# A change to a kernel

A Trainium2 kernel in raw Bass. Each change is traced through the code before it is run; then its result is given, and at the end why.

## The inputs

From the reference program:

~~~python
D_MODEL = 1024
BATCH = 1
SEQ = 512
DEPTH = 1
CHUNK = 64
MIX_WIDTH = D_MODEL
LRU_WIDTH = MIX_WIDTH // 2
ATT_WIDTH = MIX_WIDTH - LRU_WIDTH
LRU_BLOCKS = 8
LRU_BLOCK_W = LRU_WIDTH // LRU_BLOCKS
CONV_W = 4
LRU_C = 8.0
ATT_HEADS = 8
ATT_HEAD_DIM = ATT_WIDTH // ATT_HEADS
Q_BLOCK = 128
D_FF = -(-8 * D_MODEL // (3 * 256)) * 256
IN_COLS = 2 * LRU_WIDTH + 3 * ATT_WIDTH
EPS = 1e-6
GRID_W = 64
HEAD_DIM = 64
NA_HEADS = 8
NA_KH_MAX = 8
NA_KW = 16
NA_QBLK = 16
NA_BAND = 2 * NA_KW
NA_W = NA_HEADS * HEAD_DIM
GQA_HEADS = 8
GQA_KV_HEADS = 2
GQA_QBLK = 128
ROPE_THETA = 10000.0
GQA_Q_W = GQA_HEADS * HEAD_DIM
GQA_KV_W = GQA_KV_HEADS * HEAD_DIM
MEM_TOKENS = 256
MEM_HEADS = 4
MEM_HEAD_DIM = 128
MEM_W = MEM_HEADS * MEM_HEAD_DIM
N_BRANCH = 3
BRANCH_WIDTH = 512
GATE_W = N_BRANCH * D_MODEL
IN_W = 3 * NA_W + GQA_Q_W + 2 * GQA_KV_W + MEM_W + GATE_W
N_EXPERTS = 16
EC_CAPACITY_FACTOR = 2
D_FF_EXPERT = 1024
LN_EPS = 1e-5
RMS_EPS = 1e-6
NEG_INF = -1e30
def setup_inputs(seed=0):
    out = dict(first_inputs(seed))
    for name, value in second_inputs(seed + 1).items():
        if name != "x":
            out[name + "_2"] = value
    return out
def setup_inputs(seed=0):
    import zlib
    import numpy as np
    out = dict(_drawn_inputs(seed))
    spreads = {}
    factors = {'b_rg': 8.0,
     'b_ig': 8.0,
     'b_gate_2': 8.0,
     'na_rpb_2': 28.167,
     'gqa_q_gain_2': 8.0,
     'gqa_k_gain_2': 8.0,
     'ln2_b_2': 2.751}
    for name, (base, spread) in spreads.items():
        noise = np.random.default_rng([zlib.crc32(name.encode()), seed]).standard_normal(out[name].shape)
        drawn = base * np.exp(spread * noise) if base else spread * noise
        out[name] = __import__('jax').numpy.asarray(drawn.astype(out[name].dtype))
    for name, factor in factors.items():
        out[name] = (out[name] * factor).astype(out[name].dtype)
    return out
~~~

## The kernel

This version passes the check below. Parts that the changes do not touch are left out, as marked.

~~~python
from contextlib import ExitStack
import numpy as np
import concourse.bass as bass
from concourse import mybir
P = 128
S = 512
D = 1024
KT = D // P
TT = S // P
UC = 256
DFF = 2816
E = 16
# ... lines 13 to 21 left out
ALPHA = 2.0 ** 0.25
# ... lines 23 to 28 left out
AX = mybir.AxisListType.X
C_ID, C_LT, C_NEG, C_NAM, C_ONE, C_TC = 0, 128, 256, 384, 480, 608
C_EPS6, C_EPS5, C_COS, C_SIN, C_IOTA = 612, 613, 614, 742, 870
C_N1 = C_IOTA
# ... lines 33 to 38 stand in the diff
                 dh=None, dl=None, nf=0, T=TT, k0=0, cols=UC, scale=None, perm=False, f32=False, const=1.0, n0=0,
                 d=0, grow=None, rows=None,
                 att=None, h=0, half=0, n=0, hs=(), qt=(), nkt=(), a=None):
        self.kind, self.counts, self.after, self.kw, self.dst, self.src = kind, counts, after, kw, dst, src
        self.u, self.w, self.c0, self.K, self.mode, self.evac = u, w, c0, K, mode, evac
        self.nt, self.row0, self.who, self.r0 = nt, row0, who, r0
        self.dh, self.dl, self.nf, self.T, self.scale = dh, dl, nf, T, scale
        self.perm, self.f32, self.const, self.n0 = perm, f32, const, n0
        self.d, self.grow, self.rows = d, grow, rows
        self.k0, self.cols = k0, cols
# ... lines 49 to 51 left out
def number(plan):
    at = {}
    for st in plan:
        st.at = dict(at)
        for s, n in st.counts.items():
            at[s] = at.get(s, 0) + n
        st.end = dict(at)
    return at
def build(nc, x, w_in, w_out, w_ffn_in, w_ffn_out, mem, w_in2, w_memkv, w_branch, w_out2, w_router,
# ... lines 61 to 63 left out
    def at(name, kb, shape, dt=F32):
        return nc.alloc_sbuf_tensor_at(name, shape, dt, offset=base + int(kb * 1024), align_bytes=32)
    def sem(name):
        return ctx.enter_context(nc.semaphore(name))
    XH = at("XH", 0, [P, KT, S], F32R)
    XL = at("XL", 16, [P, KT, S], F32R)
# ... lines 70 to 75 left out
    XN = at("XN", 64, [P, TT, D])
# ... lines 77 to 98 left out
    RAW = at("RAW", R0, [P, 2, KT * UC])
# ... lines 100 to 103 left out
    KTT = at("KTT", R0 + 24, [P, 4, S])
# ... lines 105 to 113 left out
    GFIN = at("GFIN", R0 + 24, [P, D])
    LN1R = at("LN1R", 8, [P, 2, D])
    RES = at("RES", 64, [P, TT, D])
    LGP = at("LGP", 32, [P, S])
    SEL = at("SEL", 34, [P, E])
    LNC = at("LNC", 180.9375, [P, 2, KT])
    GT = [at(f"GT{i}", kb, [P, 2, 2, S]) for i, kb in enumerate((72, 88, R0 + 40))]
    MG = at("MG", R0 + 48, [P, KT, S])
    X = at("X", 160.5, [P, TT, D])
# ... lines 123 to 129 stand in the diff
    PB = at("PB", 189.5, [P, 2, 2, S])
    SN = PB[:, :, :, M:]
    PT = at("PT", 197.5, [P, 4, 256])
    KVT = at("KVT", 201.5, [P, TT, 256])
# ... lines 134 to 149 left out
    YHM = at("YHM", 40, [P, D], F32R)
# ... lines 151 to 158 left out
    LN2R = at("LN2R", 0, [P, 2, D])
# ... lines 160 to 165 left out
    X2H = at("X2H", 64, [P, TT, D], F32R)
    X2L = at("X2L", 80, [P, TT, D], F32R)
    ps = [ctx.enter_context(nc.psum_tensor(f"bank{i}", [P, 512], F32)) for i in range(8)]
    LIN, SB, TR, PV = ps[0:3], ps[3:5], ps[5:7], ps[7]
    TXB = [TR[0], TR[1], SB[0], SB[1]]
# ... lines 171 to 173 left out
    TX8 = [TR[0], TR[1], SB[0], SB[1], LIN[1], LIN[2], LIN[0], TR[0]]
    ones = CST[:, C_ONE:C_ONE + P]
    def vec(c, n=1):
# ... lines 177 to 183 stand in the diff
    x_in = [sem(f"x_in{t}") for t in range(TT)]
    consts_in, vec_in, mem_in, rows_in, b48_in, xre_in, out_in, bd_in, bd0, moe_in = (
        sem(n) for n in "consts_in vec_in mem_in rows_in b48_in xre_in out_in bd_in bd0 moe_in".split())
    xd = nc.dram_tensor("x_saved", (S, D), F32, kind="Internal").ap().rearrange("(t p) d -> p t d", p=P)
    win_rpb = nc.dram_tensor("win_rpb", (16, 120, 48), F32, kind="Internal").ap()
    win_in = sem("win_in")
# ... lines 190 to 195 stand in the diff
        if v > 0:
            e.wait_ge(s[name], v)
    plan = []
    units, results, txs = [], [], []
    narrow = []
    lin_of, prev_of = [], []
    def add(kind, counts, **kw):
        st = Step(kind, counts, **kw)
        plan.append(st)
        return st
    def unit(w, c0, K, mode, evac, dst=None, src="x", nt=S, row0=0, k0=0, split=0, **kw):
        nres = {"F": 2, "T": nt // 256, "wide": TT}[mode]
        sh = []
        for r in range(nres):
            if evac == "ffn":
                sh.append("act" if r == 0 else "dve")
            elif evac in ("accX", "mixX", "branch"):
                sh.append("dve")
            elif evac in ("gate", "naq", "scaled"):
                sh.append("act")
            else:
                sh.append("act" if (r + len(units)) % 2 else "dve")
        counts = dict(w_hi=1, w_lo=1, res=nres, evA=sh.count("act"), evD=sh.count("dve"))
        if evac == "ffn":
            counts.update(act_hi=1, act_lo=1)
        if split:
            counts.update(res=split, evA=sh[:split].count("act"), evD=sh[:split].count("dve"))
        st = add("unit", counts, u=len(units), w=w, c0=c0, K=K, mode=mode, evac=evac, dst=dst, src=src,
                 nt=nt, row0=row0, who=sh, r0=len(results), k0=k0, cols=512 if mode == "wide" else UC, kw=kw)
        units.append(st)
        take_banks(st)
        st.now = range(split or nres)
        return st
    def rest(st, now=None):
        now = now or range(len(st.now), len(st.who))
        sh = [st.who[r] for r in now]
        more = add("rest", dict(res=len(sh), evA=sh.count("act"), evD=sh.count("dve")), a=st)
        more.now = now
        return more
    def in_two(*args, first=1, **kw):
        made = []
        return [lambda: made.append(unit(*args, split=first, **kw)), lambda: rest(made[0])]
    def in_parts(*args, parts, **kw):
        made = []
# ... lines 240 to 248 left out
    def tx(src, dh, dl, nf, T, scale=None, perm=False, f32=False, const=1.0, **kw):
        st = add("tx", dict(tx_ps=nf, tx_hi=nf, tx_lo=0 if f32 else nf), src=src, dh=dh, dl=dl, nf=nf,
                 T=T, scale=scale, perm=perm, f32=f32, const=const, n0=len(txs), kw=kw)
        txs.extend([st] * nf)
        return st
    def rms(src, dst, d, grow=None, **kw):
        return add("rms", dict(sd=TT, rc=TT, nrm=TT), src=src, dst=dst, d=d, grow=grow, kw=kw)
# ... lines 256 to 297 left out
    win, win2 = w_in[0], w_in2[0]
    def memk(j):
        return lambda: unit(w_memkv[0], UC * j, KT, "F", "copy", dst=lambda r: MKT[:, 2 * j + r, :], src="m", nt=M)
# ... lines 301 to 303 left out
    rms(X, XN, D, ready=x_in)
    tx(XN, XH, XL, KT, TT, scale=V_GMIX, feeds="x", by_token=True)
# ... lines 306 to 322 left out
    def made(args, kw, now):
# ... lines 324 to 328 left out
    def vals(j, now=True):
        return made((win, 2048 + UC * j, KT, "T", "copy"),
                    dict(dst=lambda r: VT[:, 2 * r:2 * r + 2, UC * j:UC * j + UC]), now)
    qkv, keyed = [], []
    add("ahead", {}, u=len(units) + 1)
    add("lroot", dict(lsq=2, lin=1), after=lgu)
    queries(0)
    add("ahead", {}, u=len(units) + 1)
    add("lscan", dict(lrec=1))
    keyed.append(keys(0))
    qkv.append(vals(0))
    add("sigset", {})
    def norm_sum():
        st = add("lnorm", dict(res=1, evA=1, lrs=1), after=qkv[1], who=["act"], r0=len(results))
        take_banks(st)
    def out_half(j, h, unit=unit, **kw):
        return unit(w_out[0], 512 * j, 4, "wide", "accX", src=("xl", "ya")[h], row0=512 * h, part=h, **kw)
    def halves(part):
        return in_two(*part[0], **part[1])
    q1, k1, v1 = (halves(f(1, False)) for f in (queries, keys, vals))
# ... lines 349 to 355 stand in the diff
    add("asum", dict(ass=1, asq=1, arc=1, rat=1), after=stick_last)
    add("gains", {})
    for j in range(2):
        out_half(j, 1)
    rms(X, XN, D, after=plan[-1])
    memv(0)()
    tx(XN, XH, XL, KT, TT, scale=V_GFFN, feeds="x")
    for f0, nf in ((0, 8), (8, 8), (16, 6)):
        for f in range(f0, f0 + nf):
# ... lines 365 to 380 stand in the diff
        return (win2, 2304 + UC * j, KT, "F", "scaled"), dict(dst=lambda r: QM[:, 2 * j + r, :], scale=float(P) ** -0.5)
    def gate_home(g, j):
        return MG[:, 2 * j:2 * j + 2, :] if g == 0 else GT[(2 * g + j // 2 - 2) % 3][:, j % 2, :, :]
    def gate(g, j):
        return (win2, 2816 + D * g + UC * j, KT, "F", "gate"), dict(g=g, j=j)
    def branch(g, j):
        return (w_branch[0, g], UC * j, 4, "F", "branch"), dict(src=f"y{g}", g=g, j=j)
    def whole(part):
        args, kw = part
        return unit(*args, **kw)
    def pieces_of(*parts):
        return [f for args, kw in parts for f in in_two(*args, **kw)]
    bands = []
    def na_band():
# ... lines 395 to 410 stand in the diff
    na_band()
    na_band()
    na_band()
    na_band()
    small = pieces_of(nav(1), nak(1), naq(1), *(gate(0, j) for j in range(4)), gate(1, 0), gate(1, 1))
# ... lines 416 to 420 left out
    gqm_parts = pieces_of(gqm(0))
    tx(GQT, QG, None, 4, TT, f32=True, const=0.125, loose=True)
    gqm_parts[0]()
    gq = tx(KVT, KG, None, 2, TT, f32=True, twice=True, loose=True)
    gqm_parts[1]()
    small = pieces_of(gqm(1), branch(0, 0), gate(1, 2), branch(0, 1), gate(1, 3), branch(0, 2), gate(2, 0),
                      branch(0, 3), gate(2, 1))
    gl = attention("gqa", 4, 4, {i: [f] for i, f in enumerate(small)}, lambda i: gq)
    b0_last = units[-1]
# ... lines 430 to 446 left out
    for k0 in (0, 4):
        for j in range(2):
            unit(w_out2[0], 512 * j, 4, "wide", "accX" if k0 else "mixX", k0=k0, row0=P * k0,
                 later=KT - k0 - 4)
# ... lines 451 to 456 left out
    for st, r in results:
# ... lines 458 to 462 left out
    for st in txs:
# ... lines 464 to 468 left out
    def bank_free(e, st, n):
        if prev_of[n] is not None:
            evacuated(e, prev_of[n])
        if lin_of[n] == 2:
            wait(e, "e_ab", st.at)
            wait(e, "mx", st.at)
            wait(e, "p", st.at)
    class Chain:
        def __init__(self, e, name):
            self.e, self.s, self.n = e, sem(name), 0
# ... lines 479 to 508 left out
    def score_bank_free(e, a, j):
# ... lines 510 to 514 left out
        if q is not None:
            b = atts[q // 2]
            name = {"stick": "e_ab", "na": "mx"}.get(b.att)
            if name:
                e.wait_ge(s[name], b.at.get(name, 0) + q % 2 + 1)
# ... lines 520 to 558 left out
    ring_in = [sem(f"ring_in{i}") for i in range(RS)]
    once_in = {n: sem(f"once_in{n}") for n in ONCE}
    used_half = sem("used_half")
    row1_ps, spread1, row_ps, spread, resid, whole = (sem(n) for n in "row1_ps spread1 row_ps spread resid whole".split())
    (used, oht, ssr, gth, xsc, su, hm, tp, hc, yh, yl, sct, acc) = (
        sem(n) for n in "used oht ssr gth xsc su hm tp hc yh yl sct acc".split())
    GU = [LIN[0], LIN[1], LIN[2], PV]
    YB = [[LIN[2], PV] if g % 2 else SB for g in range(E // 2)]
    FB = [LIN[0:2], [LIN[2], PV], TR, SB]
# ... lines 568 to 580 left out
    LAST = E // 2 - 1
    FIN = (0, 2, 3, 1)
    last_in = [sem(f"last_in{h}") for h in range(2)]
    row_half, fsc, fct = sem("row_half"), sem("fsc"), sem("fct")
    def scattered_last(t, h):
        return 7 + h if t == FIN[-1] else 3 * h + FIN.index(t) + 1
    def experts_sp(sp):
# ... lines 588 to 601 left out
        wait(sp, "pv", total)
# ... lines 603 to 666 left out
    def experts_act(act, chain):
# ... lines 668 to 672 left out
        for k in range(0, KT, 2):
            act.wait_ge(s["xt_ps"], k + 1)
            A(X2T[:, k, :], TX8[k][:, :], ACT.Identity, scale=LNC[:, 0, k:k + 1],
              bias=LNC[:, 1, k:k + 1]).then_inc(s["xtA"], 1)
# ... lines 677 to 690 left out
        A(LTR[:, :], CST[:, C_LT:C_LT + P], ACT.Identity, scale=-1.0,
          bias=CST[:, C_ONE:C_ONE + 1]).then_inc(s["rtok"], 1)
        A(ONR[:, :], ones, ACT.Copy).then_inc(s["rtok"], 1)
        def outputs(g):
# ... lines 695 to 697 left out
            dst = YH7 if g == LAST else YHM
# ... lines 699 to 702 left out
        def residual_rows(q):
            act.wait_ge(row1_ps, q + 1)
            A(LN1R[:, q // 2, 512 * (q % 2):512 * (q % 2) + 512], LIN[q % 2][:, :], ACT.Copy,
              scale=ALPHA).then_inc(spread1, 1)
# ... lines 707 to 709 left out
        def tokens(p, batches):
            for d in (2 * j + i for j in batches for i in range(2)):
                act.wait_ge(gth, KT * p + d + 1)
                bank = SB[d % 2][:, 0:QE * CAP]
                A(XS[p % 2][:, d, :, :], bank.rearrange("p (e c) -> p e c", e=QE), ACT.Identity,
                  scale=LNC[:, 0, d:d + 1], bias=LNC[:, 1, d:d + 1]).then_inc(xsc, 1)
# ... lines 716 to 753 left out
        def root(t):
            act.wait_ge(s["fms"], (0, 3, 1).index(t) + 1)
            A(ST[:, 4 + t:5 + t], ST[:, 97 + 2 * t:98 + 2 * t], ACT.Sqrt,
              bias=CST[:, C_EPS5:C_EPS5 + 1]).then_inc(s["fsd"], 1)
        def scaled(t, turn):
# ... lines 759 to 777 left out
    def experts_dve(dve, chain):
        V, link = nc.vector, chain.link
# ... lines 780 to 887 left out
        def centred(t, turn):
            for h in range(2):
                c = slice(512 * h, 512 * h + 512)
                dst = FB[t][h][:, :] if t == FIN[-1] else X[:, t, c]
# ... lines 892 to 1159 left out
    def _(sp):
        for t in range(TT):
            sp.dma_start(X[:, t, :], xv[t]).then_inc(x_in[t], 16)
        for st in plan:
            if st.kind == "unit":
# ... lines 1165 to 1169 left out
                dst = RAW[:, u % 2, :K * st.cols].rearrange("p (k c) -> p k c", c=st.cols)
                if st.evac == "ffn":
                    for g in range(2):
                        src = st.w[:, g * DFF + st.c0:g * DFF + st.c0 + P].rearrange("(k p) c -> p k c", p=P)
                        sp.dma_start(dst[:, :, g * P:g * P + P], src).then_inc(raw_in[u % 2], 16)
                else:
                    src = st.w[st.row0:st.row0 + K * P, st.c0:st.c0 + st.cols].rearrange("(k p) c -> p k c", p=P)
                    for h in range(2):
                        kk = slice(h * K // 2, (h + 1) * K // 2)
                        sp.dma_start(dst[:, kk, :], src[:, kk, :]).then_inc(raw_in[u % 2], 16)
# ... lines 1180 to 1183 left out
            elif st is router:
                experts_sp(sp)
    @block.gpsimd
    def _(pool):
# ... lines 1188 to 1194 left out
                               wd[0].rearrange("(c q) i o -> q i c o", q=2)[q]).then_inc(bd_in, 16)
        pool.wait_ge(bd_in, 64)
        for q in range(16):
            pool.dma_start(win_rpb[q], bass.AP(rpb.tensor, rpb.offset + 15 - q, [[31, 120], [1, 48]])).then_inc(win_in, 16)
# ... lines 1199 to 1204 stand in the diff
        for st in plan:
            if st.kind == "gains":
# ... lines 1207 to 1213 stand in the diff
                pool.dma_start(X[:, :, :], xd).then_inc(xre_in, 16)
            elif st.kind == "band":
                wait(pool, "evA", st.at)
# ... lines 1217 to 1223 left out
            elif st.kind == "rope":
                t = st.half
                pool.wait_ge(s["rxn"], t + 1)
                rotate(nc.gpsimd, pool_chain.link, t, rope_views()[2], 1, (C_SIN, C_COS),
                       ALU.add).then_inc(s["rope_p"], 1)
            elif st is ln1:
                wait(pool, "res", st.at)
            elif st is router:
                pool.wait_ge(s["wrp"], 1)
                for t in range(TT):
                    if t == EARLY:
                        pool.wait_ge(s["af"], 1)
                    pool.wait_ge(s["x2h"], t + 1)
# ... lines 1237 to 1245 stand in the diff
                    pool.dma_start(B48[r::8, :, :, :].rearrange("p h r j -> p h (r j)"), src).then_inc(b48_in, 16)
            elif st.kind == "N":
                a, c = st.a, 24 + 2 * (st.a.n % 2)
                pool.wait_ge(s["rcp"], st.end["rcp"])
# ... lines 1250 to 1254 left out
    def _(act):
        chain = Chain(act, "act_chain")
        link = chain.link
# ... lines 1258 to 1264 stand in the diff
        def split_hi(u):
            if u >= len(units) or u in begun:
                return
            begun.add(u)
            n = units[u].K * units[u].cols
            act.wait_ge(raw_in[u % 2], 32 * (u // 2 + 1))
            if u >= 2:
                act.wait_ge(s["res"], units[u - 1].r0)
# ... lines 1273 to 1276 left out
        def evacuate(st, now):
            if st.evac == "gate" and st.kw["g"] == 1 and st.kw["j"] < 2:
                act.wait_ge(s["band1"], 16 * 4 * 4)
            if st.evac == "gate" and st.kw["g"] == 0:
                wait(act, "rope", now.at)
                wait(act, "rope_p", now.at)
                wait(act, "res", mem_last.end)
            for r in now.now:
# ... lines 1285 to 1295 left out
                elif st.evac == "gate":
                    wait(act, "evD", now.at)
                    ins = A(gate_home(st.kw["g"], st.kw["j"])[:, r, :], bank[:, :], ACT.Tanh, scale=0.5,
                            bias=vec(V_BG + 8 * st.kw["g"] + 2 * st.kw["j"] + r))
# ... lines 1300 to 1307 left out
        def pre_scores(a):
            n = a.n
            if n == 0:
                act.wait_ge(s["lrec"], 1)
            for j in range(2):
# ... lines 1313 to 1315 left out
                act.wait_ge(s["qk"], 2 * n + j + 1)
                A(SK[:, n % 2, j, :nk], score_bank(a, j)[:, :nk], ACT.Sigmoid, scale=-1.0)
                A(SE[:, n % 2, j, :nk], score_bank(a, j)[:, :nk], ACT.Sigmoid).then_inc(s["e_ab"], 1)
        def exponentials(a):
            n = a.n
            if n >= 2:
                act.wait_ge(s["tr"], n - 1)
                wait(act, "rcp", a.at, 1)
            for j in range(2):
                nk = a.nkt[j] * P
                act.wait_ge(s["mx"], a.at.get("mx", 0) + j + 1)
# ... lines 1327 to 1330 left out
        for st in plan:
# ... lines 1332 to 1337 left out
            elif k == "tx":
                for f in range(st.nf):
                    act.wait_ge(s["tx_ps"], st.n0 + f + 1)
                    src, dst = TXB[(st.n0 + f) % 4][:, :st.T * P], st.dh[:, f, :]
                    if "by_token" in st.kw:
                        src = ps[f][:, :]
                    if "norm" in st.kw:
                        src, dst = tokens_first(st, f, src, st.dh)
                    scale = st.const if st.scale is None else vec(st.scale + f)
                    A(dst, src, ACT.Copy, scale=scale).then_inc(s["tx_hi"], 1)
                    if "by_token" in st.kw and f == KT // 2 - 1:
                        half = slice(KT // 2 * UC, KT * UC)
                        A(WH[:, 0, half], RAW[:, 0, half], ACT.Copy).then_inc(s["w_hi"], 1)
            elif k == "rms" and "ready" in st.kw:
                for t in range(TT):
                    act.wait_ge(st.kw["ready"][t], 16)
                    link(A(XN[:, t, :], st.src[:, t, :], ACT.Square, accum_out=ST[:, t:t + 1]))
                    if t == 0:
                        act.wait_ge(consts_in, 32)
                    A(ST[:, 4 + t:5 + t], ST[:, t:t + 1], ACT.Sqrt, scale=1.0 / st.d, bias=eps6).then_inc(s["sd"], 1)
                split_hi(0)
# ... lines 1359 to 1364 stand in the diff
                    dump = (XN[:, t, :] if t == TT - 1 else
                            (PB[:, t, :, :] if t < 2 else PT[:, :, :]).rearrange("p a b -> p (a b)"))
                    link(A(dump, st.src[:, t, :], ACT.Square, accum_out=ST[:, t:t + 1]))
                    A(ST[:, 4 + t:5 + t], ST[:, t:t + 1], ACT.Sqrt, scale=1.0 / st.d, bias=eps6).then_inc(s["sd"], 1)
            elif k == "ln":
                for t in range(TT):
                    act.wait_ge(s["ms"], st.at.get("ms", 0) + t + 1)
                    A(ST[:, 4 + t:5 + t], ST[:, 97 + 2 * t:98 + 2 * t], ACT.Sqrt,
                      bias=CST[:, C_EPS5:C_EPS5 + 1]).then_inc(s["sd"], 1)
                    if t < TT - 1:
                        act.wait_ge(s["rc"], st.at.get("rc", 0) + t + 1)
                        A(X[:, t, :], X[:, t, :], ACT.Identity, scale=ST[:, 8 + t:9 + t],
                          bias=ST[:, 12 + t:13 + t]).then_inc(s["t1A"], 1)
                    if t < EARLY:
                        act.wait_ge(s["t1A"], t + 1)
                        A(X2H[:, t, :], X[:, t, :], ACT.Copy).then_inc(s["x2h"], 1)
            elif k == "ahead":
                split_hi(st.u)
            elif k == "lgate":
                for c in range(4):
                    for w, dst in enumerate((LR, LI)):
                        act.wait_ge(s["gmm"], 2 * c + w + 1)
                        A(dst[:, c, :], (SB, TR)[c % 2][w][:, :], ACT.Sigmoid,
                          bias=vec((V_BRG, V_BIG)[w] + c)).then_inc(s["sig"], 1)
            elif k == "lprep":
# ... lines 1390 to 1392 left out
                A(ST[:, 32:36], ST[:, 32:36], ACT.Ln, bias=one).then_inc(s["lexp"], 1)
            elif k == "ldecay":
                act.wait_ge(s["lgl"], 1)
# ... lines 1396 to 1401 left out
                ins.then_inc(s["lt"], 1)
            elif k == "lroot":
                wait(act, "evA", st.after.end)
                wait(act, "evD", st.after.end)
                A(LG[:, :, :], LG[:, :, :], ACT.Gelu_apprx_tanh).then_inc(s["lsq"], 1)
                act.wait_ge(s["lm2"], 1)
                A(LTH[:, :, :], LTH[:, :, :], ACT.Sqrt).then_inc(s["lsq"], 1)
            elif k == "lsquare":
                act.wait_ge(s["lrec"], 1)
                wait(act, "res", st.after.end)
                A(YSQ[:, :, :], YL_[:, :, :], ACT.Square).then_inc(s["ysq"], 1)
            elif k == "lnorm":
                act.wait_ge(s["res"], st.r0 + 1)
                A(ST[:, 32:36], LIN[lin_of[st.r0]][:, 0:TT], ACT.Sqrt, scale=1.0 / 512, bias=eps6).then_inc(s["evA"], 1)
                act.preload_act_table_set("sigmoid_and_others")
            elif k == "lsplit":
                wait(act, "res", st.after.end)
                for c in range(4):
                    A(XH[:, c, :], YL_[:, c, :], ACT.Copy, scale=vec(V_GLRU + c)).then_inc(s["yhi"], 1)
            elif k == "rope":
                act.wait_ge(s["rms_q"], st.half + 1)
                A(ST[:, 114:124], ST[:, 104:114], ACT.Sqrt, bias=eps6).then_inc(s["rsd_q"], 1)
# ... lines 1424 to 1429 left out
            elif k == "C":
                act.wait_ge(s["tr"], st.a.n + 1)
                if st.a.n:
                    act.wait_ge(s["pv"], st.a.n)
                for o, i in pieces(st.a, 0):
                    ins = A(o, i, ACT.Copy)
                ins.then_inc(s["ptA"], 1)
            elif k == "asum":
                act.wait_ge(s["asq"], 1)
                A(ST[:, 36:40], ST[:, 124:128], ACT.Sqrt, scale=1.0 / 512, bias=eps6).then_inc(s["arc"], 1)
            elif k == "O" and st.a.att == "stick":
                src, hi, _ = features(st.a)
                act.wait_ge(s["pv"], st.a.n + 1)
                A(SQ[:, :], src, ACT.Square).then_inc(s["sq"], 1)
                A(hi, src, ACT.Copy, scale=vec(V_GATT + st.a.h)).then_inc(s["ohi"], 1)
            elif k == "O":
                src, hi, _ = features(st.a)
                act.wait_ge(s["pv"], st.a.n + 1)
                if st.a.att == "mem":
                    wait(act, "res", b0_last.end)
                A(hi, src, ACT.Copy).then_inc(s["ohi"], 1)
            elif k == "msplit":
                wait(act, "evD", st.at)
                wait(act, "res", st.at)
                for f in range(st.n0, st.n0 + st.n):
                    A(XH[:, f, :], MG[:, f, :], ACT.Copy, scale=0.5).then_inc(s["ms_hi"], 1)
        experts_act(act, chain)
    @block.vector
    def _(dve):
        chain = Chain(dve, "dve_chain")
        link = chain.link
        V = nc.vector
        begun = set()
        def split_lo(u):
            if u >= len(units) or u in begun:
                return
            begun.add(u)
            n = units[u].K * units[u].cols
            if u == 0:
                dve.wait_ge(s["w0_hi"], 1)
                V.tensor_tensor(WL[:, 0, :n // 2], RAW[:, 0, :n // 2], WH[:, 0, :n // 2].bitcast(F32),
                                ALU.subtract).then_inc(s["w0_lo"], 1)
                return
            dve.wait_ge(s["w_hi"], u + 1)
            V.tensor_tensor(WL[:, u % 2, :n], RAW[:, u % 2, :n], WH[:, u % 2, :n].bitcast(F32),
                            ALU.subtract).then_inc(s["w_lo"], 1)
        def evacuate(st, now):
            for r in now.now:
# ... lines 1478 to 1484 left out
                if st.evac == "ffn":
# ... lines 1486 to 1489 left out
                    dve.wait_ge(s["act_hi"], st.end["act_hi"])
# ... lines 1491 to 1521 left out
                else:
                    V.tensor_copy(st.dst(r), shaped(st, bank)).then_inc(s["evD"], 1)
        def deviation(t):
            dve.wait_ge(s["sd"], ln1.at.get("sd", 0) + t + 1)
# ... lines 1526 to 1528 left out
        def weights(a):
# ... lines 1530 to 1536 left out
            for j in range(2):
                ed = SE[:, n % 2, j, nk - P:nk]
                dve.wait_ge(s["e_ab"], 2 * n + j + 1)
# ... lines 1540 to 1544 left out
            if n >= 2:
                dve.wait_ge(s["tr"], n - 1)
# ... lines 1547 to 1550 left out
        def maxima(a):
            n, v = a.n, [0, 0]
            for i in range(0 if a.att == "na" else 2, 3):
                for j in range(2):
# ... lines 1555 to 1557 left out
                    if i == (0 if a.att == "na" else 2):
                        dve.wait_ge(s["qk"], 2 * n + j + 1)
# ... lines 1560 to 1571 left out
                    else:
                        V.tensor_reduce(ST[:, 16 + c:17 + c], src, AX, ALU.max, negate=True).then_inc(s["mx"], 1)
                        continue
                    v[j] = chain.sign(ins)
        def output(a):
            n = a.n
            src, hi, lo = features(a)
            dve.wait_ge(s["ohi"], a.o.end["ohi"])
# ... lines 1580 to 1590 left out
        def rope(st):
            H = 10
            xn, t12, _ = rope_views()
            wait(dve, "evA", st.after.end)
            wait(dve, "evD", st.after.end)
            t = st.half
            if t:
                dve.wait_ge(s["rope_p"], t)
# ... lines 1599 to 1611 left out
            V.tensor_tensor(xn[:, 8:10, :], xn[:, 8:10, :],
                            vec(V_GQ + 64, 64).unsqueeze(1).to_broadcast([P, 2, 64]), ALU.mult).then_inc(s["rxn"], 1)
            dve.wait_ge(s["rxn"], t + 1)
            ins = rotate(V, link, t, t12, 0, (C_COS, C_SIN), ALU.subtract)
            ins.then_inc(s["rope"], 1)
# ... lines 1617 to 1623 stand in the diff
            elif k == "N":
                reciprocals(st)
            elif k == "tx" and not st.f32:
                for f in range(st.nf):
# ... lines 1628 to 1631 left out
                    if "norm" in st.kw:
# ... lines 1633 to 1636 left out
                    if st.scale is None:
                        ins = V.tensor_tensor(lo, src, hi, ALU.subtract)
                    else:
                        ins = V.scalar_tensor_tensor(lo, src, vec(st.scale + f), hi, ALU.mult, ALU.subtract)
                    ins.then_inc(s["tx_lo"], 1)
                    if "by_token" in st.kw and f == KT // 2 - 1:
                        half = slice(KT // 2 * UC, KT * UC)
# ... lines 1644 to 1646 left out
            elif k == "rms" and "ready" in st.kw:
                for t in range(TT):
                    dve.wait_ge(s["sd"], t + 1)
                    V.reciprocal(ST[:, 8 + t:9 + t], ST[:, 4 + t:5 + t]).then_inc(s["rc"], 1)
                    dve.wait_ge(s["rc"], t + 1)
                    V.tensor_scalar(XN[:, t, :], X[:, t, :], ST[:, 8 + t:9 + t], None, ALU.mult).then_inc(s["nrm"], 1)
                split_lo(0)
# ... lines 1654 to 1672 stand in the diff
                link(V.reciprocal(ST[:, 11:12], ST[:, 7:8]))
                V.tensor_scalar(X[:, TT - 1, :], X[:, TT - 1, :], ST[:, 102:103], ST[:, 11:12],
                                ALU.subtract, ALU.mult).then_inc(s["t1D"], 1)
                dve.wait_ge(wr_in, 16)
# ... lines 1677 to 1680 left out
            elif k == "conv":
                wait(dve, "evA", st.after.end)
                wait(dve, "evD", st.after.end)
# ... lines 1684 to 1687 left out
                last = 2 * st.half + 1
                for c in (last - 1, last):
# ... lines 1690 to 1699 left out
            elif k == "lprep":
                dve.wait_ge(s["lexp"], 1)
                link(V.tensor_tensor(ST[:, 32:36], ST[:, 32:36], ST[:, 36:40], ALU.add))
                V.tensor_scalar(ST[:, 40:44], ST[:, 32:36], 8.0, None, ALU.mult)
                V.tensor_scalar(ST[:, 44:48], ST[:, 32:36], -8.0, None, ALU.mult).then_inc(s["lgl"], 1)
            elif k == "lmul":
                dve.wait_ge(s["lt"], 1)
                link(V.tensor_tensor(TMP[:, :, :], LR[:, :, :], LR[:, :, :], ALU.mult))
                V.scalar_tensor_tensor(LTH[:, :, :], TMP[:, :, :], 1.0, LTH[:, :, :],
                                       ALU.add, ALU.mult).then_inc(s["lm2"], 1)
            elif k == "lroot":
                link(V.tensor_tensor(LI[:, :, :], LI[:, :, :], LC[:, :, :], ALU.mult))
                dve.wait_ge(s["lsq"], 2)
                V.tensor_tensor(LI[:, :, :], LI[:, :, :], LTH[:, :, :], ALU.mult).then_inc(s["lin"], 1)
            elif k == "lscan":
                dve.wait_ge(s["lin"], 1)
# ... lines 1716 to 1718 left out
                V.tensor_tensor(YL_[:, :, :], TMP[:, :, :], LG[:, :, :], ALU.mult).then_inc(s["lrec"], 1)
            elif k == "lsum":
                dve.wait_ge(s["ysq"], 1)
                link(V.tensor_tensor(YSQ[:, 0:2, :], YSQ[:, 0:2, :], YSQ[:, 2:4, :], ALU.add))
                V.tensor_tensor(YSQ[:, 0, :], YSQ[:, 0, :], YSQ[:, 1, :], ALU.add).then_inc(s["ysm"], 1)
            elif k == "lnorm":
                wait(dve, "evA", st.end)
# ... lines 1726 to 1732 left out
            elif k == "lsplit":
                for c in range(4):
                    dve.wait_ge(s["yhi"], c + 1)
                    V.scalar_tensor_tensor(XL[:, c, :], YL_[:, c, :], vec(V_GLRU + c), XH[:, c, :].bitcast(F32),
                                           ALU.mult, ALU.subtract).then_inc(s["ylo"], 1)
# ... lines 1738 to 1741 left out
            elif k == "C" and st.counts["ptD"]:
                dve.wait_ge(s["tr"], st.a.n + 1)
                if st.a.n:
                    dve.wait_ge(s["pv"], st.a.n)
                for o, i in pieces(st.a, 1):
                    ins = V.tensor_copy(o, i)
                ins.then_inc(s["ptD"], 1)
# ... lines 1749 to 1759 left out
    def _(pe):
        T = nc.tensor
        pe.wait_ge(consts_in, 32)
        def product(st, now):
# ... lines 1764 to 1769 left out
            if st.src == "a":
                wait(pe, "act_lo", st.at, st.kw["later"])
            if st.src == "xl":
                wait(pe, "ylo", st.at)
            if st.src == "ya":
                wait(pe, "o", stick_last.end)
            if st.evac == "branch":
                wait(pe, "o", y_done[st.kw["g"]].end)
# ... lines 1778 to 1784 left out
            if by_tiles:
                wait(pe, "tx_lo", fresh.at)
            elif step_by is None:
                fed = [q for q in plan[:i0] if q.kind == "tx" and (q.dh is XHs or q.kw.get("feeds") == st.src)]
                if fed:
                    wait(pe, "tx_lo", fed[-1].end)
            else:
                wait(pe, "tx_lo", fresh.at)
            if st.u >= mix_first:
                wait(pe, "ms_lo", st.at, st.kw["later"])
# ... lines 1795 to 1799 left out
            for r in now.now:
# ... lines 1801 to 1821 left out
                else:
                    for i in range(2):
                        t = slice((2 * r + i) * P, (2 * r + i + 1) * P)
                        if by_tiles:
                            wait(pe, "tx_lo", fresh.at, -2 * (2 * r + i + 1))
# ... lines 1827 to 1836 left out
        def qk(a, j):
# ... lines 1838 to 1849 left out
        def scores(a, j):
# ... lines 1851 to 1855 left out
            T.matmul(o, q, kk, start=True, stop=True).then_inc(s["qk"], 1)
# ... lines 1857 to 1869 left out
        for st in plan:
# ... lines 1871 to 1875 left out
            elif k == "tx":
                if "landed" in st.kw:
                    pe.wait_ge(*st.kw["landed"])
                for t in range(TT if "by_token" in st.kw else 0):
                    pe.wait_ge(s["nrm"], t + 1)
# ... lines 1881 to 1888 left out
                wait(pe, "rope", st.at)
                wait(pe, "rope_p", st.at)
                banks_idle(st)
                wait(pe, "p", st.at)
                wait(pe, "e_ab", st.at)
                for f in range(st.nf):
                    n = st.n0 + f
                    if f >= 4:
                        hi, lo = tx_free[n - 4]
                        pe.wait_ge(s["tx_hi"], hi)
                        if lo:
                            pe.wait_ge(s["tx_lo"], lo)
# ... lines 1901 to 1954 left out
            elif k == "O":
# ... lines 1956 to 1961 left out
                for kt in range(a.nkt[0]):
                    first, last = kt == 0, kt == a.nkt[0] - 1
# ... lines 1964 to 1991 left out
    for at, f in ((C_COS, np.cos), (C_SIN, np.sin)):
# ... lines 1993 to 1995 left out
def kernel(**inputs):
# ... lines 1997 to 2002 left out
    vecs = np.concatenate(
# ... lines 2004 to 2006 left out
    rows = np.concatenate([a["norm_final"][None], a["ln1_g_2"], a["ln1_b_2"], a["ln2_g_2"], a["ln2_b_2"]])
# ... lines 2008 to 2015 left out
    args = {k: nc.dram_tensor(k, v.shape, F32, kind="ExternalInput").ap() for k, v in arrays.items()}
    args["out"] = nc.dram_tensor("out", (1, S, D), F32, kind="ExternalOutput").ap()
    build(nc, **args)
    return _run(nc, [arrays], core_ids=[0]).results[0]["out"]
~~~

## The check

Each version is built for the chip and then run in the instruction-level simulator with its race detector on. The run must end, and the outputs must be finite and agree with the reference within bounds. A version can fail by a data race, a semaphore race, a deadlock, NaN or inf, wrong values, a read of memory that it has not written, or a refusal by the build. The simulator fills memory that was never written with NaN and refuses most reads of bytes that still belong to an earlier tile.

## Change 1, to the kernel above

~~~diff
--- before.py
+++ after.py
@@ -33,6 +33,7 @@
 C_N = C_IOTA + S
 V_GMIX, V_GFFN, V_CW, V_CB, V_BRG, V_BIG, V_LAM, V_GLRU, V_GATT, V_BG, V_GQ = 0, 8, 16, 32, 36, 40, 44, 48, 52, 56, 80
 V_N = 80 + 128
+V_GFIN = V_N
 class Step:
     def __init__(self, kind, counts, after=None, kw=None, dst=None, src=None,
                  u=None, w=None, c0=0, K=KT, mode=None, evac=None, nt=S, row0=0, who=(), r0=0,
@@ -123,7 +124,7 @@
     ONCE.update({n: [X[:, 2 * i + h, :] for h in range(2)] for i, n in enumerate(IN_X)})
     B48 = at("B48", 160.5, [P, 8, 8, 48])
     CST = at("CST", 176.5, [P, C_N1])
-    VEC = at("VEC", 180, [P, V_N])
+    VEC = at("VEC", 180, [P, V_N + KT])
     ST = at("ST", 181, [P, 128])
     MKT = at("MKT", 181.5, [P, 4, M])
     MV = at("MV", 185.5, [P, 2, 512])
@@ -177,7 +178,7 @@
         return VEC[:, c:c + n]
     raw_in = [sem(f"raw_in{i}") for i in range(2)]
     names = """w_hi w_lo res evA evD act_hi act_lo tx_ps tx_hi tx_lo ms sd rc nrm conv gmm sig ysm w0_hi w0_lo
-               lexp lgl lt lm2 lsq lin lrec ysq yn yhi ylo qk mx e_ab msk p tr ptA ptD pv o rope rxn rope_p
+               lexp lgl lt lm2 lsq lin lrec ysq yn yhi ylo grown qk mx e_ab msk p tr ptA ptD pv o rope rxn rope_p
                ms_hi ms_lo saved band0 band1 x2h x2l lgp lgs afp af top ixp rtok cols colg rcp pn ohi t1A t1D wrp xt_ps xtA xtD lgc lg2 sq ass rat lrs asq arc fms fsd fnr ftn fnrm""".split()
     names.extend(["rms_q", "rsd_q"])
     s = {n: sem(n) for n in names}
@@ -190,6 +191,7 @@
     rows2_in = sem("rows2_in")
     wr_in = sem("wr_in")
     lnc_in = sem("lnc_in")
+    gfin_in = sem("gfin_in")
     late_in = sem("late_in")
     def wait(e, name, values, less=0):
         v = values.get(name, 0) - less
@@ -349,7 +351,7 @@
     fill = {0: [q1[0]], 1: [q1[1]], 2: [k1[0]], 3: [lambda: keyed.append(k1[1]())], 4: [v1[0]],
             5: [lambda: qkv.append(v1[1]())],
             6: [lambda: add("lsquare", dict(ysq=1), after=qkv[1]), lambda: add("lsum", dict(ysm=1)), memk(0)],
-            7: [lambda: add("lsplit", dict(yhi=4, ylo=4), after=qkv[1])], 8: [norm_sum, memk(1)],
+            7: [lambda: add("lsplit", dict(yhi=4, ylo=4), after=qkv[1])], 8: [memk(1), norm_sum],
             **dict(zip((9, 10, 12, 13, 14, 15, 16, 17),
                        ([f] for j in range(2) for f in out_half(j, 0, in_parts, parts=TT))))}
     stick_last = attention("stick", 4, 4, fill, lambda i: qkv[i // 8])
@@ -365,16 +367,19 @@
             unit(w_ffn_in[0], P * f, KT, "F", "ffn", f=f - f0)
         for k0 in (0, 4):
             for j in range(2):
-                unit(w_ffn_out[0], 512 * j, min(4, nf - k0), "wide", "accX", src="a", k0=k0, row0=P * (f0 + k0),
-                     later=max(0, nf - k0 - 4))
-    fin = rms(X, X, D, grow=GFIN, after=plan[-1])
+                last = f0 + k0 + 4 >= 22 and j == 1
+                made = unit(w_ffn_out[0], 512 * j, min(4, nf - k0), "wide", "accX", src="a", k0=k0,
+                            row0=P * (f0 + k0), later=max(0, nf - k0 - 4), split=2 * last, lows_later=last)
+                if last:
+                    add("ahead", {}, u=len(units))
+                    rest(made)
+    fin = rms(X, XN, D, after=plan[-1], out=True)
     mem_last = memv(1)()
-    save = add("save", dict(saved=16))
-    txx = tx(X, XH, XL, KT, TT, norm=fin)
+    txx = tx(XN, XH, XL, KT, TT, scale=V_GFIN, feeds="x")
     def naq(j):
         return (win2, UC * j, KT, "F", "naq"), dict(dst=lambda r: QT[:, 2 * j + r, :])
-    def nak(j):
-        return (win2, 512 + UC * j, KT, "F", "copy"), dict(dst=lambda r: KTT[:, 2 * j + r, :])
+    def nak(j, evac="copy"):
+        return (win2, 512 + UC * j, KT, "F", evac), dict(dst=lambda r: KTT[:, 2 * j + r, :], scale=1.0)
     def nav(j):
         return (win2, 1024 + UC * j, KT, "T", "copy"), dict(dst=lambda r: VN[:, 2 * r:2 * r + 2, UC * j:UC * j + UC])
     def gqm(j):
@@ -395,16 +400,25 @@
         bands.append(add("band", {f"band{len(bands) // 4}": 16 * 4}, half=len(bands) // 4, h=len(bands) % 4))
     for j in range(2):
         unit(win2, 1536 + UC * j, KT, "T", "copy", dst=lambda r, j=j: GQT[:, 2 * r:2 * r + 2, UC * j:UC * j + UC])
+        if j == 0:
+            add("grow", dict(grown=TT))
+            save = add("save", dict(saved=16))
+            bias = add("bias", {})
     kvu = [unit(win2, 2048, KT, "T", "copy", dst=lambda r: KVT[:, 2 * r:2 * r + 2, :], split=1)]
     def rope_tile(t):
         add("rope", dict(rope=1, rxn=1, rope_p=1), half=t, after=kvu[t // 2])
     rope_tile(0)
     kvu.append(rest(kvu[0]))
-    whole(naq(0))
+    naq0 = pieces_of(naq(0))
+    naq0[0]()
     rope_tile(1)
+    naq0[1]()
     add("ahead", {}, u=len(units) + 1)
+    nak0 = pieces_of(nak(0, "scaled"))
+    nak0[0]()
     rope_tile(2)
-    nak0 = whole(nak(0))
+    nak0 = nak0[1]()
+    add("ahead", {}, u=len(units) + 1)
     rope_tile(3)
     narrow.append(True)
     whole(nav(0))
@@ -1199,6 +1213,8 @@
         for i in range(2):
             with nc.allow_non_contiguous_dma(reason="a column per partition"):
                 pool.dma_start(LNC[:, i, :], rows[1 + i].rearrange("(k p) -> p k", p=P)).then_inc(lnc_in, 16)
+        with nc.allow_non_contiguous_dma(reason="a column per partition"):
+            pool.dma_start(VEC[:, V_GFIN:V_GFIN + KT], rows[0].rearrange("(k p) -> p k", p=P)).then_inc(gfin_in, 16)
         pool.wait_ge(consts_in, 32)
         pool.wait_ge(late_in, 32)
         pool.dma_start(wr_rows, w_router[0].rearrange("(k p) e -> p k e", p=P)).then_inc(wr_in, 16)
@@ -1207,7 +1223,7 @@
                 wait(pool, "qk", st.at)
                 pool.dma_start(GFIN[:, :], rows[0].partition_broadcast(P)).then_inc(rows_in, 16)
             elif st.kind == "save":
-                wait(pool, "nrm", st.at)
+                wait(pool, "grown", st.at)
                 pool.dma_start(xd, X[:, :, :]).then_inc(s["saved"], 16)
             elif st.kind == "reload":
                 wait(pool, "res", st.at)
@@ -1237,9 +1253,8 @@
                     nc.gpsimd.tensor_tensor(X2L[:, t, :], X[:, t, :], X2H[:, t, :].bitcast(F32),
                                             ALU.subtract).then_inc(s["x2l"], 1)
                 experts_pool(pool, pool_chain.link)
-            elif st is txx:
+            elif st is bias:
                 wait(pool, "saved", st.at)
-                wait(pool, "tx_lo", st.end)
                 pool.wait_ge(win_in, 16 * 16)
                 for r in range(8):
                     src = bass.AP(win_rpb.tensor, (7 - r) * 48, [[120 * 48, 16], [15 * 48, 8], [1, 8 * 48]])
@@ -1258,7 +1273,7 @@
         A = nc.scalar.activation
         for a, b in ((C_ID, C_LT), (C_ONE, C_COS)):
             act.dma_start(CST[:, a:b], consts[:, a:b]).then_inc(consts_in, 16)
-        act.dma_start(VEC[:, :], vecs).then_inc(vec_in, 16)
+        act.dma_start(VEC[:, :V_N], vecs).then_inc(vec_in, 16)
         act.preload_act_table_set("sqrt_and_others")
         eps6, eps5, one = CST[:, C_EPS6:C_EPS6 + 1], CST[:, C_EPS5:C_EPS5 + 1], CST[:, C_ONE:C_ONE + 1]
         begun = set()
@@ -1359,6 +1374,7 @@
                 act.wait_ge(vec_in, 16)
             elif k == "rms":
                 if st is fin:
+                    act.wait_ge(gfin_in, 16)
                     act.preload_act_table_set("sqrt_and_others")
                 for t in range(TT):
                     wait(act, "evD", st.at, TT - 1 - t)
@@ -1617,7 +1633,8 @@
         for st in plan:
             k = st.kind
             if k == "unit":
-                split_lo(st.u + 1)
+                if not st.kw.get("lows_later"):
+                    split_lo(st.u + 1)
                 evacuate(st, st)
             elif k == "rest":
                 evacuate(st.a, st)
@@ -1654,19 +1671,18 @@
                 dve.wait_ge(consts_in, 32)
                 dve.wait_ge(vec_in, 16)
             elif k == "rms":
-                if st.grow is not None:
-                    dve.wait_ge(rows_in, 16)
+                if st is fin:
+                    dve.wait_ge(gfin_in, 16)
                 for t in range(TT):
                     r = ST[:, 8 + t:9 + t]
                     wait(dve, "sd", st.at, -t - 1)
                     V.reciprocal(r, ST[:, 4 + t:5 + t]).then_inc(s["rc"], 1)
                     wait(dve, "rc", st.at, -t - 1)
-                    if st.grow is None:
-                        ins = V.tensor_scalar(st.dst[:, t, :], st.src[:, t, :], r, None, ALU.mult)
-                    else:
-                        ins = V.scalar_tensor_tensor(st.dst[:, t, :], st.src[:, t, :], r, st.grow[:, :],
-                                                     ALU.mult, ALU.mult)
-                    ins.then_inc(s["nrm"], 1)
+                    V.tensor_scalar(st.dst[:, t, :], st.src[:, t, :], r, None, ALU.mult).then_inc(s["nrm"], 1)
+            elif k == "grow":
+                dve.wait_ge(rows_in, 16)
+                for t in range(TT):
+                    V.tensor_tensor(X[:, t, :], XN[:, t, :], GFIN[:, :], ALU.mult).then_inc(s["grown"], 1)
             elif k == "ln":
                 wait(dve, "evD", st.at)
                 dve.wait_ge(s["sd"], st.end["sd"])
~~~

### Trace

1. The diff, in order.
- `V_GFIN = V_N` = 208; `VEC` grows from 208 to 216 columns.
- New semaphores `grown`, `gfin_in`.
- Fill slot 8 becomes `memk(1)`, then `norm_sum`.
- The last `w_ffn_out` unit is split 2+2, with an `ahead` between and `lows_later`.
- `fin` writes `XN`, not `X`; `txx` reads `XN` with scale `V_GFIN` and `feeds="x"`.
- `nak` gains `evac` and `scale`.
- `grow`, `save`, `bias` follow the first GQT unit.
- `naq(0)` and `nak(0)` are split around ropes; there is one more `ahead`.
- Pool loads gains into `VEC`, saves after `grown`, and fills `B48` at `bias`.
- ACT loads only `VEC[:, :V_N]`; ACT and DVE wait on `gfin_in`.
- DVE gets a `grow` branch writing `X`, reading `XN` and `GFIN`.

2. `VEC` bytes. It starts at 180 KiB; 216·4 = 864 bytes. `LNC` starts at 180.9375 KiB, 960 bytes on. `LNC` takes 2·8·4 = 64 bytes and ends at 181, where `ST` begins. `CST` takes 870·4 = 3480 bytes from 176.5, below 180. No printed tensor is touched.

3. Who writes columns 208..215? `pool.dma_start(VEC[:, V_GFIN:V_GFIN + KT], rows[0].rearrange("(k p) -> p k", p=P)).then_inc(gfin_in, 16)`. The shape is [128, 8], as for each `LNC` row. The ACT DMA now stops at `V_N`, so the two writes are disjoint. Both readers run after `fin`, where ACT and DVE each wait `gfin_in` for 16. The Trainium skill (DMA page) says only the full 16 means that all data landed, and 16 is what is waited for. Closed.

4. Last FFN product. f0=16, nf=6: k0=0 gives 20, not last; k0=4 gives 24, last only at j=1. K = min(4, 2) = 2. `split=2*last` is 0 elsewhere and 2 here. Counts are res=2, evD=2, then `rest` with range(2, 4), res=2, evD=2; the total is 4 as before. `who` is all dve for accX. `fin` on ACT waits `evD` less TT-1-t: less 3 at t=0, less 0 at t=3, so each token is in X first.

5. Can `lows_later` starve a unit? DVE skips `split_lo(u+1)` at the unit; `add("ahead", {}, u=len(units))` has u = made.u+1, the next unit `memv(1)`. The DVE `ahead` branch is not printed, but earlier `ahead` steps name the next units too and DVE keeps a `begun` set. `split_lo` waits `w_hi` ≥ u+1, and `split_hi` needs, besides its `raw_in`, only `res` ≥ made.r0, met before made's own results. No cycle.

6. Fill slot 8. `norm_sum` takes its result number when called, so r0 and bank follow the new plan order on every engine. `lsum` and `lsplit` remain ahead of it (slots 6, 7), and the first `out_half` is in slot 9, after it. `memk(1)` reads source "m" and needs nothing of lnorm. The bank rotation is hidden, but waits use `lin_of` and `prev_of` built from the same list. Closed as far as the lines print.

7. `fin` into `XN`. ACT dumps `XN[:, 3, :]` at t=3 and raises `sd`; DVE waits `sd`, then writes `XN[:, 3, :]`: ordered. Dumps for t<3 go to PB and PT. Does anything else own 64..80 KiB then? XN[0] is written by DVE after its evacuations of tokens 0..3 of the last product, which PE made from source "a". The address of those activations is left out. That the dump avoids XN[0..2] is a hint of sharing, not proof. The question stays open.

8. `txx`. Its form matches the FFN transpose `tx(XN, XH, XL, KT, TT, scale=V_GFFN, feeds="x")`. ACT writes hi = gain·bank; DVE does (bank·gain) − hi. XN = X·r and the gain runs along features, which are partitions after the transpose, so `vec(st.scale + f)` is the right per-partition scalar. `feeds == "x"` makes the product right behind it wait `tx_lo` tile by tile, and later products of source "x" find it in `fed` and wait `tx_lo`. Values agree with the old X·r·g.

9. `grow`. DVE wrote XN in `fin`; its `tx_lo` work for `txx` depends on ACT's `tx_hi`, thus on PE transposes of the finished XN, so an earlier chain covers the same-engine read. `rows_in` 16 covers GFIN. X's older readers are ACT squares (awaited by `sd`) and DVE itself. PE no longer reads X in `txx`.

10. Save and bias. `wait(pool, "grown", st.at)` gives 4, the four increments. The DMA then reads X; `bias` waits `saved` 16 before writing B48 (160.5 to 172.5, inside X). The dropped `tx_lo` wait guarded PE's reads of X in `txx`, which no longer exist. `st is bias` is a plan step in `build`, assigned at j==0. Closed.

11. GFIN and KTT both start at R0+24. `nak(0)` now goes to ACT ("scaled") and may write KTT[:, 0, :] over GFIN. Is that after `grow`? DVE makes the low weights of `nak(0)` at the `naq(0)` unit, later than `grow` in its stream. The Trainium skill (TensorE page) calls the DVE queue strict FIFO. PE needs that `w_lo`, and ACT needs PE's `res`. So `grow` has issued and completed ahead of that increment. Closed.

12. The first GQT unit is evacuated before `grow`, and the second's weights are split before it too. If GQT lay in 64..80 KiB, XN would be lost. GQT's address is left out. GT[0] at 72 is written only at gate(1, 0), after `band1`, long after `grow`.

13. Splits of naq and nak. Let naq be u: order is u[0], rope 1, u[1], ahead u+2, nak u+1 [0], rope 2, nak[1], ahead u+3. `split_hi(u+2)` waits `res` ≥ units[u+1].r0, naq complete, and naq's rest is already in PE's stream. `split_hi(u+3)` waits nak complete, likewise. Ropes 0 and 1 hang on kvu[0], 2 and 3 on the rest, already appended. Rope 2 on DVE waits `rope_p` 2, which pool gives after `rxn` 2, with no need of nak. No cycle. `nak0` is now a `rest`, with `.end`, as `keyed` and `kvu` already hold.

14. Extra kw: `scale=1.0` reaches kw; "copy" ignores it in the printed DVE branch. A "scaled" evacuation by 1.0 is a plain copy. Two more semaphores join those printed.

15. Weighing. Every printed wait covers its new access. The riskiest new access is DVE's write of XN[:, 0..2] in `fin` and its survival until `grow`; the read side is closed by `wait(pool, "grown", st.at)` and the weight chain, while the layout of 64..80 KiB is hidden. If that layout shares space with no order between the accesses, a data race comes first. On the printed lines, a pass is expected.

Verdict before the run: it passes the check (chance of passing: 71 in 100).

### Result

The version passed the check.

## Why change 1 passed

A near version failed with a data race:

~~~text
RaceCondition: Single-core race (core 0)
WRITE(B48_123) without proper synchronization with prior op WRITE(X_122) which is DVE instruction #392, but this WRITE is only synchronized with DVE instructions through #391. The current op is SDMA packets on SWDGE queue 0 (qPoolDynamic) engines 0,1,2,3,4,5,6,7,8,9,10,11,12,13,14,15 (#25 on engine 0).
Prior Instruction I-3723 : DVE TensorTensor wait:S[rows_in]>=16 out=[dt.float32@X_122_set:[[4096, 128], [1, 1024]]] in=[dt.float32@XN_57_set:[[4096, 128], [1, 1024]], dt.float32@GFIN_112_set:[[1024, 128], [1, 1024]]] op=AluOpType.mult  update:S[grown]++1
[cut]
~~~

From that version to this one:

~~~diff
--- before.py
+++ after.py
@@ -377,6 +377,4 @@
     mem_last = memv(1)()
     txx = tx(XN, XH, XL, KT, TT, scale=V_GFIN, feeds="x")
-    add("grow", dict(grown=TT))
-    save = add("save", dict(saved=16))
     def naq(j):
         return (win2, UC * j, KT, "F", "naq"), dict(dst=lambda r: QT[:, 2 * j + r, :])
@@ -403,4 +401,8 @@
     for j in range(2):
         unit(win2, 1536 + UC * j, KT, "T", "copy", dst=lambda r, j=j: GQT[:, 2 * r:2 * r + 2, UC * j:UC * j + UC])
+        if j == 0:
+            add("grow", dict(grown=TT))
+            save = add("save", dict(saved=16))
+            bias = add("bias", {})
     kvu = [unit(win2, 2048, KT, "T", "copy", dst=lambda r: KVT[:, 2 * r:2 * r + 2, :], split=1)]
     def rope_tile(t):
@@ -1252,7 +1254,6 @@
                                             ALU.subtract).then_inc(s["x2l"], 1)
                 experts_pool(pool, pool_chain.link)
-            elif st is txx:
+            elif st is bias:
                 wait(pool, "saved", st.at)
-                wait(pool, "tx_lo", st.end)
                 pool.wait_ge(win_in, 16 * 16)
                 for r in range(8):
~~~

The easiest place to break was the reuse of X's bytes: `B48` starts at 160.5, as X does. The passing version puts `grow`, `save` and `bias` in that plan order. At `bias`, `wait(pool, "saved", st.at)` therefore demands 16. The save itself follows `wait(pool, "grown", st.at)`, which demands 4, one per `grow` write. So each fill of `B48` follows the save's read of X and all four DVE writes.

In the near version the fill hung on `txx`, which stood ahead of `grow` and `save` in the plan. `number` sets `st.at` before a step's own counts, so `saved` was absent at `txx`, its value was 0, and `if v > 0` emitted no wait. Only `wait(pool, "tx_lo", st.end)` tied the fill to DVE. The message fits: the `B48_123` write is synchronized through DVE #391, likely the last `tx_lo` instruction, while #392 is a `grow` write to `X_122` that waits on `rows_in` and updates `grown`. Pool would also have issued the fill ahead of the save's DMA.

The rule comes from the code: a wait taken from `st.at` with nothing added covers only earlier plan steps. The overlap comes from the two `at` offsets, and the missing order is confirmed by the message.

On a chip. No chip run of this version is shown, and a pass in the simulator leaves that open.

The trace in hindsight. The forecast was right. Step 10 decided it: four `grown` increments before the save, then 16 on `saved` before `B48`. It did not say that the second value depends on `bias` standing after `save` in the plan, which is what the near version lacked. Step 12 is false in "GT[0] at 72 is written only at gate(1, 0)": `gate_home` also gives `GT[0]` for gate(1, 1), gate(2, 2) and gate(2, 3), all later than `grow`. The pass settles, for the checker, the doubts of steps 7 and 12 over 64 to 80 KiB. Those steps rested on left-out addresses; steps 5 and 6 rested partly on the left-out `ahead` branch and bank rotation.

To carry over. When a wait takes its value from counts before a plan step, and a producer is moved or added, check that the consumer's step stands after the producer; otherwise the value can be 0 and the wait is not emitted, which leaves reused bytes unguarded.
